# Start-up reordering: PE warm-up matmuls, an earlier third weight load, deferred RMS statistics, and a two-bank first input projection

A Trainium2 kernel in Tile, reviewed for correctness before it was run.

## The reference

~~~python
import math, functools
import jax, jax.numpy as jnp
from jax import lax
import numpy as np
D_MODEL = 1024
BATCH = 1
SEQ = 512
DEPTH = 1
DEC_BATCH = 8
DEC_SEQ = 8
PAST_LEN = 4096
PAGE_SIZE = 128
P_DIM = 256
H_A = 4
DH_A = 64
E_A = 2 * DH_A
H_R = 4
K_R = 128
V_R = 128
HGRN_CHUNK = 32
Q_BLOCK = 128
N_GROUPS = 4
EXPERTS_PER_GROUP = 4
N_EXPERTS = N_GROUPS * EXPERTS_PER_GROUP
TOP_K = 2
D_EXPERT = 256
ROPE_THETA = 10000.0
EPS = 1e-6
NEG_INF = -1e30
ATT_WIDTH = H_A * E_A
REC_WIDTH = H_R * V_R
IN_WIDTHS = (2 * H_A * DH_A, 2 * H_A * DH_A, H_A * E_A, H_R * K_R, H_R * K_R, H_R * V_R, H_R * V_R, D_MODEL, D_MODEL)
D_IN = sum(IN_WIDTHS)
kernel_name = 'diffattn_hgrn2_hmoe_hybrid_step'
def _rmsnorm(x, g):
    xf = x.astype(jnp.float32)
    y = xf * lax.rsqrt(jnp.mean(xf * xf, axis=-1, keepdims=True) + EPS) * g.astype(jnp.float32)
    return y.astype(x.dtype)
def _rope(x, pos):
    half = DH_A // 2
    inv_freq = ROPE_THETA ** (-jnp.arange(half, dtype=jnp.float32) / half)
    ang = pos.astype(jnp.float32)[:, None] * inv_freq[None, :]
    cos = jnp.cos(ang)[:, None, None, :]
    sin = jnp.sin(ang)[:, None, None, :]
    xf = x.astype(jnp.float32)
    x1, x2 = xf[..., :half], xf[..., half:]
    return jnp.concatenate([x1 * cos - x2 * sin, x2 * cos + x1 * sin], axis=-1).astype(x.dtype)
def _online_softmax_update(carry, s, v):
    m, l, acc = carry
    m_new = jnp.maximum(m, s.max(-1))
    alpha = jnp.exp(m - m_new)
    p = jnp.exp(s - m_new[..., None])
    l = l * alpha + p.sum(-1)
    acc = acc * alpha[..., None] + jnp.einsum('bhcts,bshe->bhcte', p, v.astype(jnp.float32))
    return m_new, l, acc
def _attend_prompt(q, k, v):
    B, S = q.shape[:2]
    nb = S // Q_BLOCK
    scale = DH_A ** -0.5
    qb = q.reshape(B, nb, Q_BLOCK, H_A, 2, DH_A).transpose(1, 0, 2, 3, 4, 5)
    key_pos = jnp.arange(S)
    vf = v.astype(jnp.float32)
    def block(args):
        qi, start = args
        s = jnp.einsum('bthcd,bshcd->bhcts', qi, k).astype(jnp.float32) * scale
        q_pos = start + jnp.arange(Q_BLOCK)
        s = jnp.where(key_pos[None, :] <= q_pos[:, None], s, NEG_INF)
        p = jax.nn.softmax(s, axis=-1)
        return jnp.einsum('bhcts,bshe->bhcte', p, vf)
    o = lax.map(block, (qb, jnp.arange(nb) * Q_BLOCK))
    return o.transpose(1, 2, 3, 0, 4, 5).reshape(B, H_A, 2, S, E_A)
def _attend_sample(q, k_new, v_new, cache_k, cache_v, page_table, layer):
    B, T = q.shape[:2]
    scale = DH_A ** -0.5
    m0 = jnp.full((B, H_A, 2, T), NEG_INF, jnp.float32)
    l0 = jnp.zeros((B, H_A, 2, T), jnp.float32)
    a0 = jnp.zeros((B, H_A, 2, T, E_A), jnp.float32)
    def page_step(carry, pages):
        kp = cache_k[layer, pages]
        vp = cache_v[layer, pages]
        s = jnp.einsum('bthcd,bshcd->bhcts', q, kp).astype(jnp.float32) * scale
        return _online_softmax_update(carry, s, vp), None
    carry, _ = lax.scan(page_step, (m0, l0, a0), page_table.T)
    s = jnp.einsum('bthcd,bshcd->bhcts', q, k_new).astype(jnp.float32) * scale
    s = jnp.where(jnp.tril(jnp.ones((T, T), bool)), s, NEG_INF)
    m, l, acc = _online_softmax_update(carry, s, v_new)
    return acc / l[..., None]
def _hgrn2(q, f_logit, v, lb, s0):
    B, T = q.shape[:2]
    C = math.gcd(T, HGRN_CHUNK)
    n = T // C
    f = lb + (1.0 - lb) * jax.nn.sigmoid(f_logit.astype(jnp.float32))
    g = jnp.log(f)
    k = 1.0 - f
    def chunks(a):
        return a.astype(jnp.float32).reshape(B, n, C, H_R, a.shape[-1]).transpose(1, 0, 3, 2, 4)
    tril = jnp.tril(jnp.ones((C, C), bool))
    def step(S, xs):
        qc, kc, vc, gc = xs
        b = jnp.cumsum(gc, axis=2)
        qe = qc * jnp.exp(b)
        A = jnp.where(tril, jnp.einsum('bhtk,bhsk->bhts', qe, kc * jnp.exp(-b)), 0.0)
        o = jnp.einsum('bhts,bhsv->bhtv', A, vc) + jnp.einsum('bhtk,bhkv->bhtv', qe, S)
        b_last = b[:, :, -1:, :]
        S = jnp.exp(b_last[:, :, 0, :])[..., None] * S + jnp.einsum('bhsk,bhsv->bhkv', kc * jnp.exp(b_last - b), vc)
        return S, o
    S, o = lax.scan(step, s0.astype(jnp.float32), (chunks(q), chunks(k), chunks(v), chunks(g)))
    return o.transpose(1, 0, 3, 2, 4).reshape(B, T, H_R, V_R), S
def _hier_moe(h, w_rg, b_rg, w_re, b_re, w_gate, w_up, w_down):
    pg = jax.nn.softmax((h @ w_rg + b_rg).astype(jnp.float32), axis=-1)
    p_top, g_idx = lax.top_k(pg, 1)
    le = (h @ w_re + b_re).astype(jnp.float32).reshape(-1, N_GROUPS, EXPERTS_PER_GROUP)
    le = jnp.einsum('ng,nge->ne', jax.nn.one_hot(g_idx[:, 0], N_GROUPS, dtype=jnp.float32), le)
    v2, e_idx = lax.top_k(le, TOP_K)
    w2 = jax.nn.softmax(v2, axis=-1) * p_top
    expert_id = g_idx * EXPERTS_PER_GROUP + e_idx
    combine = jnp.einsum('nk,nke->ne', w2, jax.nn.one_hot(expert_id, N_EXPERTS, dtype=jnp.float32)).astype(h.dtype)
    y = jnp.zeros_like(h)
    for grp in range(N_GROUPS):
        sl = slice(grp * EXPERTS_PER_GROUP, (grp + 1) * EXPERTS_PER_GROUP)
        a = jnp.einsum('nd,edf->nef', h, w_gate[sl])
        u = jnp.einsum('nd,edf->nef', h, w_up[sl])
        hid = jax.nn.silu(a) * u * combine[:, sl, None]
        y = y + jnp.einsum('nef,efd->nd', hid, w_down[sl])
    return y
def _decoder_layer(i, x, p, pos, attend, s0, g_mix, w_in, lam, g_subln, lb_param, g_rec,
                   w_branch_a, w_branch_r, w_out, g_ffn, w_route_group, b_route_group,
                   w_route_expert, b_route_expert, w_exp_gate, w_exp_up, w_exp_down,
                   g_ple, w_ple_gate, w_ple):
    B, T, _ = x.shape
    h = _rmsnorm(x, g_mix[i])
    proj = h @ w_in[i]
    q_a, k_a, v_a, q_r, f_r, i_r, g_r, gate_a, gate_r = jnp.split(proj, list(np.cumsum(IN_WIDTHS)[:-1]), axis=-1)
    q_a = _rope(q_a.reshape(B, T, H_A, 2, DH_A), pos)
    k_a = _rope(k_a.reshape(B, T, H_A, 2, DH_A), pos)
    v_a = v_a.reshape(B, T, H_A, E_A)
    o2 = attend(q_a, k_a, v_a)
    lam_init = 0.8 - 0.6 * math.exp(-0.3 * i)
    lamf = lam[i].astype(jnp.float32)
    lam_val = jnp.exp(jnp.sum(lamf[0] * lamf[1])) - jnp.exp(jnp.sum(lamf[2] * lamf[3])) + lam_init
    od = (o2[:, :, 0] - lam_val * o2[:, :, 1]).transpose(0, 2, 1, 3)
    y_a = (_rmsnorm(od, g_subln[i]) * (1.0 - lam_init)).reshape(B, T, ATT_WIDTH).astype(x.dtype)
    lb = jnp.cumsum(jax.nn.softmax(lb_param.astype(jnp.float32), axis=0), axis=0)[i].reshape(H_R, K_R)
    o_r, s_new = _hgrn2(jax.nn.silu(q_r).reshape(B, T, H_R, K_R), f_r.reshape(B, T, H_R, K_R),
                        i_r.reshape(B, T, H_R, V_R), lb, s0)
    y_r = _rmsnorm(o_r, g_rec[i]) * jax.nn.silu(g_r.reshape(B, T, H_R, V_R).astype(jnp.float32))
    y_r = y_r.reshape(B, T, REC_WIDTH).astype(x.dtype)
    merged = jax.nn.sigmoid(gate_a) * (y_a @ w_branch_a[i]) + jax.nn.sigmoid(gate_r) * (y_r @ w_branch_r[i])
    x = x + merged @ w_out[i]
    hf = _rmsnorm(x, g_ffn[i]).reshape(B * T, D_MODEL)
    x = x + _hier_moe(hf, w_route_group[i], b_route_group[i], w_route_expert[i], b_route_expert[i],
                      w_exp_gate[i], w_exp_up[i], w_exp_down[i]).reshape(B, T, D_MODEL)
    hp = _rmsnorm(x, g_ple[i])
    x = x + jax.nn.sigmoid(hp @ w_ple_gate[i]) * (p[i] @ w_ple[i])
    return x, k_a, v_a, s_new
def setup_inputs(seed: int = 0) -> dict:
    key = jax.random.key(seed)
    ks = jax.random.split(key, 32)
    n_pages = PAST_LEN // PAGE_SIZE
    n_used = DEC_BATCH * n_pages
    n_phys = n_used + (n_used + 3) // 4
    f32 = jnp.float32
    def nrm(k, shape, scale):
        return jax.random.normal(k, shape, f32) * scale
    def gain(k, shape):
        return 1.0 + 0.02 * jax.random.normal(k, shape, f32)
    perm = jax.random.permutation(ks[7], n_phys)[:n_used]
    return {
        'x_prompt': nrm(ks[0], (BATCH, SEQ, D_MODEL), 1.0),
        'x_sample': nrm(ks[1], (DEC_BATCH, DEC_SEQ, D_MODEL), 1.0),
        'p_prompt': nrm(ks[2], (DEPTH, BATCH, SEQ, P_DIM), 1.0),
        'p_sample': nrm(ks[3], (DEPTH, DEC_BATCH, DEC_SEQ, P_DIM), 1.0),
        'cache_k': nrm(ks[4], (DEPTH, n_phys, PAGE_SIZE, H_A, 2, DH_A), 1.0),
        'cache_v': nrm(ks[5], (DEPTH, n_phys, PAGE_SIZE, H_A, E_A), 1.0),
        'state_hgrn': nrm(ks[6], (DEPTH, DEC_BATCH, H_R, K_R, V_R), 0.5),
        'page_table': perm.reshape(DEC_BATCH, n_pages).astype(jnp.int32),
        'g_mix': gain(ks[8], (DEPTH, D_MODEL)),
        'w_in': nrm(ks[9], (DEPTH, D_MODEL, D_IN), D_MODEL ** -0.5),
        'lam': nrm(ks[10], (DEPTH, 4, DH_A), 0.1),
        'g_subln': gain(ks[11], (DEPTH, E_A)),
        'lb_param': nrm(ks[12], (DEPTH + 1, H_R * K_R), 0.1),
        'g_rec': gain(ks[13], (DEPTH, V_R)),
        'w_branch_a': nrm(ks[14], (DEPTH, ATT_WIDTH, D_MODEL), ATT_WIDTH ** -0.5),
        'w_branch_r': nrm(ks[15], (DEPTH, REC_WIDTH, D_MODEL), REC_WIDTH ** -0.5),
        'w_out': nrm(ks[16], (DEPTH, D_MODEL, D_MODEL), D_MODEL ** -0.5),
        'g_ffn': gain(ks[17], (DEPTH, D_MODEL)),
        'w_route_group': nrm(ks[18], (DEPTH, D_MODEL, N_GROUPS), D_MODEL ** -0.5),
        'b_route_group': nrm(ks[19], (DEPTH, N_GROUPS), 0.01),
        'w_route_expert': nrm(ks[20], (DEPTH, D_MODEL, N_EXPERTS), D_MODEL ** -0.5),
        'b_route_expert': nrm(ks[21], (DEPTH, N_EXPERTS), 0.01),
        'w_exp_gate': nrm(ks[22], (DEPTH, N_EXPERTS, D_MODEL, D_EXPERT), D_MODEL ** -0.5),
        'w_exp_up': nrm(ks[23], (DEPTH, N_EXPERTS, D_MODEL, D_EXPERT), D_MODEL ** -0.5),
        'w_exp_down': nrm(ks[24], (DEPTH, N_EXPERTS, D_EXPERT, D_MODEL), D_EXPERT ** -0.5),
        'g_ple': gain(ks[25], (DEPTH, D_MODEL)),
        'w_ple_gate': nrm(ks[26], (DEPTH, D_MODEL, D_MODEL), D_MODEL ** -0.5),
        'w_ple': nrm(ks[27], (DEPTH, P_DIM, D_MODEL), P_DIM ** -0.5),
        'g_final': gain(ks[28], (D_MODEL,)),
    }
def reference(x_prompt, x_sample, p_prompt, p_sample, cache_k, cache_v, state_hgrn, page_table,
              g_mix, w_in, lam, g_subln, lb_param, g_rec, w_branch_a, w_branch_r, w_out, g_ffn,
              w_route_group, b_route_group, w_route_expert, b_route_expert, w_exp_gate, w_exp_up,
              w_exp_down, g_ple, w_ple_gate, w_ple, g_final):
    B, S = x_prompt.shape[:2]
    T = x_sample.shape[1]
    pos_p = jnp.arange(S, dtype=jnp.int32)
    pos_s = PAST_LEN + jnp.arange(T, dtype=jnp.int32)
    weights = (g_mix, w_in, lam, g_subln, lb_param, g_rec, w_branch_a, w_branch_r, w_out, g_ffn,
               w_route_group, b_route_group, w_route_expert, b_route_expert, w_exp_gate, w_exp_up,
               w_exp_down, g_ple, w_ple_gate, w_ple)
    s0_prompt = jnp.zeros((B, H_R, K_R, V_R), jnp.float32)
    xp, xs = x_prompt, x_sample
    kp_l, vp_l, sp_l, ks_l, vs_l, ss_l = [], [], [], [], [], []
    for i in range(DEPTH):
        attend_s = functools.partial(_attend_sample, cache_k=cache_k, cache_v=cache_v,
                                     page_table=page_table, layer=i)
        xp, kp, vp, sp = _decoder_layer(i, xp, p_prompt, pos_p, _attend_prompt, s0_prompt, *weights)
        xs, k_s, v_s, s_s = _decoder_layer(i, xs, p_sample, pos_s, attend_s, state_hgrn[i], *weights)
        kp_l.append(kp); vp_l.append(vp); sp_l.append(sp)
        ks_l.append(k_s); vs_l.append(v_s); ss_l.append(s_s)
    y_prompt = _rmsnorm(xp, g_final)
    y_sample = _rmsnorm(xs, g_final)
    return (y_prompt, y_sample, jnp.stack(kp_l), jnp.stack(vp_l), jnp.stack(sp_l),
            jnp.stack(ks_l), jnp.stack(vs_l), jnp.stack(ss_l))
_drawn_inputs = setup_inputs
def setup_inputs(seed=0):
    import zlib
    import numpy as np
    out = dict(_drawn_inputs(seed))
    spreads = {}
    factors = {'g_subln': 11.857,
     'g_rec': 11.33,
     'b_route_group': 14.384,
     'b_route_expert': 26.165,
     'g_ple': 64.0,
     'g_final': 7.445,
     'g_ffn': 3.487}
    for name, (base, spread) in spreads.items():
        noise = np.random.default_rng([zlib.crc32(name.encode()), seed]).standard_normal(out[name].shape)
        drawn = base * np.exp(spread * noise) if base else spread * noise
        out[name] = __import__('jax').numpy.asarray(drawn.astype(out[name].dtype))
    for name, factor in factors.items():
        out[name] = (out[name] * factor).astype(out[name].dtype)
    return out
~~~

## The kernel before

This version passed the check below.

Parts that the change does not touch are left out, as marked.

~~~python
from collections import defaultdict
from contextlib import ExitStack
import numpy as np
import concourse.bass as bass
import concourse.tile as tile
from concourse import mybir
F32 = mybir.dt.float32
F32R = mybir.dt.float32r
BF = mybir.dt.bfloat16
I32 = mybir.dt.int32
AF = mybir.ActivationFunctionType
ALU = mybir.AluOpType
AX = mybir.AxisListType
PSUM = bass.MemoryType.PSUM
D = 1024
SEQ = 512
NB = 8
T = 8
NT = SEQ + NB * T
HALF = NT // 2
PAST = 4096
PAGE = 128
NPG = PAST // PAGE
H = 4
DH = 64
E = 128
C = 32
EPS = 1e-6
NEG = -1e30
NE = 16
DE = 256
MAXOV = 8
NTL = NE + MAXOV
ISD = 0.125
LAM_INIT = 0.2
TOK = [(0, 128), (128, 128), (256, 128), (384, 128), (512, 64)]
def _consts():
    p = np.arange(128)
    c = {}
    pos = np.concatenate([np.arange(SEQ), np.tile(PAST + np.arange(T), NB)]).astype(np.float32)
# ... lines 41 to 72 left out
CONST = _consts()
CA = ["cos", "sin"]
CR = ["rep0", "rep1"]
CC = ["upper", "lane128", "iota128"]
CB = [k for k in CONST if k not in CA + CR + CC]
COFF = {}
# ... lines 79 to 83 left out
ORDER = [1, ("kv", 0), 2, ("kv", 1), 3, ("kv", 2), ("kv", 3), 1, ("r", 0), 1, ("r", 1), 1, ("r", 2), 2, ("r", 3)]
CAPS = {"F": 21, "G": 2}
NK = 3
NV = 5
VW = 1
KA = 4
KG = 5
NMR = 15
NHY = 2
NE2 = 1
PT = ("X", "Xo", "mro")
NPE = 2
PEV = 9
NMW = 10
NY = 3
YT = "Yo",
MPACE = 98, 1
HYS = 4, 7
NMX = 0
NX = 2
SWITCH = 0.0
HOP, HOP2, DLAT = 0.2, 0.2, 2.0
PA, PB = 0.066, 2050
PLO = []
STEP = "satsbxsmcssdsnhy"
NG = 5
# ... lines 110 to 120 left out
IN_ORDER, IN_COLS = _in_cols()
IN_AT = {x: i for i, x in enumerate(IN_ORDER)}
CHUNKS = [("in", i) for i in range(44)] + [("br", i) for i in range(6)]
CHUNKS += [("out", 0), ("br", 6), ("out", 1), ("br", 7)] + [("out", i) for i in range(2, 8)]
CH_AT = {x: i for i, x in enumerate(CHUNKS)}
SM = {}
# ... lines 127 to 130 left out
NSM = _o
# ... lines 132 to 141 left out
HORDER = _horder()
# ... lines 143 to 150 left out
class Engine:
    def __init__(self, k, eng, cost):
        self.k, self.eng, self.cost, self.clk, self.last = k, eng, cost, 0.0, None
    def __getattr__(self, name):
        f = getattr(self.eng, name)
        def g(*a, **kw):
# ... lines 157 to 162 left out
            else:
                hop = 0.0 if lane.eng is None else (0.0 if self is self.k.pe else 0.06) if lane.eng is self else HOP
                self.clk = max(self.clk, lane.t + hop) + self.cost(name, a, kw)
                if self is self.k.pe:
                    if self.last is not lane:
                        self.clk += SWITCH
                    self.last = lane
# ... lines 170 to 172 left out
def _cost_pe(name, a, kw):
# ... lines 174 to 177 left out
    if rhs.dtype == F32R:
        return 0.212 if m > 64 and n <= 128 else n / 2400 + 0.003
    if rhs.dtype == F32:
        if m <= 32:
# ... lines 182 to 184 left out
def _cost_dve(name, a, kw):
    n = _free(kw.get("in_", a[1]) if name.startswith("reduce") or name == "tensor_reduce" else a[0])
    if name == "tensor_scalar":
        return 0.07 + n * 0.00085
    if name == "scalar_tensor_tensor" and not isinstance(a[2], (int, float)):
        return 0.13 + n * 0.00104
    return 0.07 + n * (0.00104 if name != "reciprocal" else 0.0063)
# ... lines 192 to 197 left out
class Kern:
    def __init__(self, tc, a, o):
# ... lines 200 to 202 left out
        nc = self.nc = NC()
        nc.raw = r
        self.dma = Engine(self, None, None)
        nc.tensor = self.pe = Engine(self, r.tensor, _cost_pe)
# ... lines 207 to 217 left out
    def run_lanes(self, until=None):
        while self.lanes if until is None else any(e.t is None for e in until):
            ok = [l for l in self.lanes if self.can(l)]
            if not ok:
# ... lines 222 to 236 left out
    def can(self, l):
        w = l.wait
        if w is None:
            return True
        if isinstance(w, Event):
            if w.t is None:
                return False
            l.t = max(l.t, w.t)
            l.wait = None
            return True
        if callable(w):
            return w() is not None
        return self.used[w[0]] + (w[1]() if callable(w[1]) else w[1]) <= self.cap[w[0]]
    def pick(self, *tags, n=1):
        def f():
            for t in tags:
                if (t[-1] == "o" if self.inner else t[-1] != "o" or self.fev.t is not None):
                    if self.used.get(t, 0) + n <= self.cap.get(t, 0) - (0 if self.gapev.t is None else self.mres if t == "mr" else self.hres if t == "H" else 0):
                        return t
            return None
# ... lines 257 to 265 left out
    def pool(self, st, name, tags, **kw):
        p = st.enter_context(self.tc.tile_pool(name=name, bufs=1, **kw))
# ... lines 268 to 270 left out
    def tl(self, tag, shape, dt=F32):
        self.n += 1
        self.take(tag)
        return self.pools[tag].tile(list(shape), dt, name=f"{tag}_{self.n}", tag=tag, bufs=self.bufs[tag])
    def f(self, dt=F32, w=NT):
        return self.tl("F", [128, w], dt)
    def t(self, pool, shape, dt=F32, tag=None):
        self.n += 1
        return pool.tile(list(shape), dt, name=f"{tag}_{self.n}", tag=tag)
    def small(self, shape, dt=F32, tag="sm"):
        self.n += 1
        w = int(np.prod(shape[1:]))
        return (self.pQ if w > 32 else self.pS).tile(list(shape), dt, name=f"{tag}_{self.n}", tag=f"{tag}{w}", bufs=8 if tag == "sm" and w <= 16 else 4 if tag == "oh" else 1 if tag in ("al", "w", "wx", "d") else 2)
# ... lines 284 to 286 left out
    def aside(self, f):
# ... lines 288 to 290 left out
        return e
    def split(self, hi, lo, src):
        self.nc.scalar.copy(hi, src)
        self.nc.vector.tensor_tensor(lo, src, hi.bitcast(F32), op=ALU.subtract)
    def rstd(self, ss, n, shape):
        nc = self.nc
        self.n += 1
        w = int(np.prod(shape[1:]))
        x, ti, y, tm = (self.pS.tile(list(shape), d, name=f"{t}_{self.n}", tag=f"{t}{w}", bufs=4)
# ... lines 300 to 330 left out
            ix = self.t(self.pR, [128, 128], I32, nm)
            nc.vector.tensor_copy(ix, t2)
            setattr(self, nm, ix)
            self.free("F", 2)
        self.free("F")
    def setup_rest(self):
        nc, a = self.nc, self.a
        lam = self.t(self.pR, [128, 4, DH], F32, "pgt")
        nc.gpsimd.dma_start(lam.rearrange("p a b -> p (a b)"), a["lam"].rearrange("(o a) b -> o (a b)", o=1).to_broadcast([128, 4 * DH]))
        ls = self.t(self.pK, [128, 2], F32, "ls")
        scr = self.small([128, DH])
        for i in range(2):
            nc.vector.scalar_tensor_tensor(scr, lam[:, 2 * i], 1.0, lam[:, 2 * i + 1], op0=ALU.mult, op1=ALU.mult,
                                           accum_out=ls[:, i:i + 1])
        nc.scalar.activation(ls, ls, AF.Exp)
        yield
        nlam = self.t(self.pK, [128, 1], F32, "nlam")
        nc.vector.scalar_tensor_tensor(nlam, ls[:, 1:2], -LAM_INIT, ls[:, 0:1], op0=ALU.add, op1=ALU.subtract)
        self.nlam = nlam
        coef = self.t(self.pK, [128, 1], F32, "coef")
        one = self.small([128, 1])
        nc.vector.tensor_scalar(one, nlam, -1.0, None, op0=ALU.add)
        nc.vector.tensor_scalar(coef, self.cb("codd"), one, 1.0, op0=ALU.mult, op1=ALU.add)
        self.coef = coef
        lb = self.smalls[:, SM["lb"][0]:SM["lb"][0] + 8].rearrange("p (a h) -> p a h", a=2)
        yield
        w = self.t(self.pK, [128, 4, 4], F32, "lbw")
        nc.vector.tensor_tensor(w[:, 0], lb[:, 0], lb[:, 1], op=ALU.max)
        nc.vector.tensor_tensor(w[:, 1], lb[:, 0], w[:, 0], op=ALU.subtract)
        nc.vector.tensor_tensor(w[:, 2], lb[:, 1], w[:, 0], op=ALU.subtract)
        nc.scalar.activation(w[:, 1:3], w[:, 1:3], AF.Exp)
        yield
        nc.vector.tensor_tensor(w[:, 2], w[:, 2], w[:, 1], op=ALU.add)
        nc.vector.reciprocal(w[:, 2], w[:, 2])
        nc.vector.tensor_tensor(w[:, 3], w[:, 1], w[:, 2], op=ALU.mult)
        fc = self.t(self.pK, [128, 4, 4], F32, "fc")
        nc.vector.tensor_scalar(fc[:, 0], w[:, 3], 0.5, 0.5, op0=ALU.mult, op1=ALU.add)
        nc.vector.tensor_scalar(fc[:, 1], w[:, 3], -0.5, 0.5, op0=ALU.mult, op1=ALU.add)
        nc.vector.tensor_scalar(fc[:, 2], fc[:, 1], -1.0, None, op0=ALU.mult)
        nc.vector.tensor_scalar(fc[:, 3], fc[:, 0], -1.0, 1.0, op0=ALU.mult, op1=ALU.add)
        self.fc = fc
        hg = self.t(self.pK, [128, 1], F32, "hgrec")
        nc.vector.tensor_scalar(hg, self.smalls[:, SM["g_rec"][0]:SM["g_rec"][0] + 1], 0.5, None, op0=ALU.mult)
        self.hgrec = hg
        self.gsub = self.smalls[:, SM["g_subln"][0]:SM["g_subln"][0] + 1]
    def lane_start(self):
        nc, a = self.nc, self.a
        self.smalls = self.t(self.pK, [128, NSM], F32, "smalls")
        e0 = self.aside(lambda: nc.sync.dma_start(self.smalls, a["smalls"]))
        ones = self.t(self.pK, [128, 128], F32, "ones")
        nc.raw.vector.memset(ones, 1.0)
        nc.raw.scalar.activation(self.small([128, 1]), ones[:, 0:1], AF.Exp)
        self.ones = ones
        self.xh, self.xl = [], []
        xr, ar = [], []
        for k in range(8):
            x = self.f()
            ar.append(self.aside(lambda: nc.sync.dma_start(x, a["xT"][:, k, :])))
            xr.append(x)
            if k == 0:
                self.issue_w(0)
                self.issue_w(1)
        self.set(self.go)
        ncb = sum(COFF[k][1] for k in CB)
        self.constb = self.t(self.pK, [128, ncb], F32, "constb")
        nc.sync.dma_start(self.constb, a["constb"])
        self.set(self.cbev)
        self.lane.t = 0.0
        pss = self.tl("aux", [128, 8])
        def square(k):
            nc.scalar.activation(xr[k], xr[k], AF.Square)
        def add(k):
            nc.vector.tensor_tensor(xr[k - 1], xr[k - 1], xr[k], op=ALU.add)
        for k in range(8):
            self.lane.t = max(self.lane.t, ar[k], e0)
            yield
            hl = self.tl("H", [128, 2, NT], F32R)
            h, l = hl[:, 0], hl[:, 1]
            g = self.smalls[:, k:k + 1]
            def parts():
                nc.scalar.activation(h, xr[k], AF.Copy, scale=g)
                if k:
                    self.aside(lambda: square(k - 1))
                nc.vector.scalar_tensor_tensor(l, xr[k], g, h.bitcast(F32), op0=ALU.mult, op1=ALU.subtract)
                self.set(self.xev[k])
                if k and k % 2 == 0:
                    self.aside(lambda: add(k - 1))
            e = self.aside(parts)
            self.xh.append(h)
            self.xl.append(l)
        self.lane.t = e
        yield
        square(7)
        add(7)
        yield
        for i, (t0, n) in enumerate(TOK):
            for k in range(0, 8, 2):
                nc.tensor.matmul(pss[:n, i:i + 1], xr[k][:, t0:t0 + n], ones[:, 0:1], start=k == 0, stop=k == 6)
        self.free("F", 8)
        sums = self.small([128, 5])
        nc.vector.memset(sums, 1.0)
        nc.vector.tensor_copy(sums[:, :4], pss[:, :4])
        nc.vector.tensor_copy(sums[:64, 4:5], pss[:64, 4:5])
        self.free("aux")
        r = yield from self.rstd(sums, D, [128, 5])
        prb = [self.tl("aux", [128, 512]), self.tl("aux", [128, 512])]
        rb = self.t(self.pJ, [128, NT], F32, "rb")
        dgs = []
        for i, (t0, n) in enumerate(TOK):
            dg = self.f(w=128)
            nc.vector.tensor_scalar(dg, self.cb("ident"), r[:, i:i + 1], None, op0=ALU.mult)
            dgs.append(dg)
        yield
        for i, (t0, n) in enumerate(TOK):
            nc.tensor.matmul(prb[i // 4][:, (i % 4) * 128:(i % 4) * 128 + n], ones[:n, :], dgs[i][:n, :n], start=True, stop=True)
        nc.vector.tensor_copy(rb[:, :512], prb[0])
        nc.vector.tensor_copy(rb[:, 512:], prb[1][:, :64])
        self.free("F", 5)
        self.free("aux", 2)
        self.rb = rb
        self.set(self.rbev)
    def lane_setup(self):
        yield self.cbev
        self.setup_pages()
        self.set(self.kvgo)
        yield self.rbev
        yield from self.setup_rest()
        self.set(self.setev)
    def issue_w(self, j):
        i, c = j // 2, slice(j % 2 * 512, j % 2 * 512 + 512)
        raw = self.tl("raw", [128, 512])
        src = self.a["w_" + CHUNKS[i][0]][CHUNKS[i][1]]
        e = self.aside(lambda: self.nc.sync.dma_start(raw, src[:, c]))
        self.wraw.append(raw)
        self.wrev[j].t = e
    def lane_wdma(self):
        nc = self.nc
        yield self.go
        for j in range(2, 120):
            yield ("raw", 1)
            self.issue_w(j)
            if j == 3:
                self.cosT, self.sinT = self.f(), self.f()
                nc.gpsimd.dma_start(self.cosT, self.a["consta"][:, 0])
                nc.gpsimd.dma_start(self.sinT, self.a["consta"][:, 1])
    def lane_wsplit(self):
        for i in range(60):
            yield self.wrev[2 * i]
            kind, j = CHUNKS[i]
            if kind != "out" or j not in HYS:
                yield ("hi", 1)
                yield ("lo", 1)
                hi, lo = self.tl("hi", [128, 1024], F32R), self.tl("lo", [128, 1024], F32R)
            else:
                yield self.midev
                yield ("Hy", 2)
                hi, lo = self.tl("Hy", [128, 1024], F32R), self.tl("Hy", [128, 1024], F32R)
            self.wsp.append((hi, lo))
            for c in range(2):
                yield self.wrev[2 * i + c]
                sl = slice(c * 512, c * 512 + 512)
                self.split(hi[:, sl], lo[:, sl], self.wraw[2 * i + c])
                self.free("raw")
                self.set(self.wev[2 * i + c])
    def in_proj(self, i):
        nc = self.nc
        sl = [slice(0, HALF), slice(HALF, NT)]
        c = CH_AT["in", i]
        yield self.wev[2 * c]
        hi, lo = (x.rearrange("p (k c) -> p k c", k=8) for x in self.wsp[c])
        z, late = None, []
        gate = IN_ORDER[i][0] in ("gg", "ga")
        for n in range(2):
            yield ("in", 1)
            ps = self.tl("in", [128, 512])
            for k in range(8):
                if i == 0 and n == 0:
                    yield self.xev[k]
                if k == 4:
                    yield self.wev[2 * c + 1]
                yield
                nc.tensor.matmul(ps[:, :HALF], hi[:, k], self.xh[k][:, sl[n]], start=k == 0, stop=False)
                nc.tensor.matmul(ps[:, :HALF], hi[:, k], self.xl[k][:, sl[n]], start=False, stop=False)
                nc.tensor.matmul(ps[:, :HALF], lo[:, k], self.xh[k][:, sl[n]], start=False, stop=k == 7)
            if n == 0:
                if gate and i < 44 - KG:
                    yield ("G", 1)
                    z = self.tl("G", [128, NT])
                else:
                    yield self.more(1)
                    z = self.f()
            if i < 2 and self.rbev.t is None:
                self.aside(lambda: nc.vector.tensor_copy(z[:, sl[n]], ps[:, :HALF]))
                late.append(n)
            else:
                if i == 2 and n == 0:
                    yield self.rbev
                e = self.aside(lambda: nc.vector.tensor_tensor(z[:, sl[n]], ps[:, :HALF], self.rb[:, sl[n]], op=ALU.mult))
            self.free("in")
        self.free("hi")
        self.free("lo")
        if late:
            self.spawn(self.lane_late(i, z, sl[late[0]].start, sl[late[-1]].stop), 3)
        elif gate:
            def spill():
                nc.scalar.activation(z, z, AF.Tanh, scale=0.5)
                if i < 44 - KG:
                    nc.scalar.dma_start(self.g_d[i], z)
            if i >= 44 - KG:
                m = IN_ORDER[i][1]
                self.gt[1, m] = z
                self.gev[1, m].t = self.aside(spill)
                return
            self.gsev[i].t = self.aside(spill)
            self.free("G")
            return
        self.z[i] = z
        if not late:
            self.zev[i].t = e
    def lane_late(self, i, z, a, b):
        yield self.rbev
        self.nc.vector.tensor_tensor(z[:, a:b], z[:, a:b], self.rb[:, a:b], op=ALU.mult)
        self.set(self.zev[i])
    def lane_main(self):
        for i in range(44):
            yield from self.in_proj(i)
        self.free("H", 8)
        self.set(self.inev)
        yield from self.branches()
        yield from self.out_second()
    def lane_gates(self):
        yield self.gatego
        for b in (1, 0):
            for m in range(8):
                if b and IN_AT["gg", m] >= 44 - KG:
                    continue
                yield ("F", 4 if self.midev.t is None else 1 + 2 * (1 - b))
                g = self.f()
                i = IN_AT["gg" if b else "ga", m]
                yield self.gsev[i]
                self.gev[b, m].t = self.aside(lambda: self.nc.gpsimd.dma_start(g, self.g_d[i]))
# ... lines 572 to 583 left out
    def rope(self, x, c0, c1, sh):
        nc = self.nc
        rot = self.rot[:, :_free(x)]
        rv = rot if sh is None else rot.rearrange("p (h n) -> p h n", h=sh)
        tab = lambda t: t[:, c0:c1] if sh is None else t[:, None, c0:c1].to_broadcast([128, sh, c1 - c0])
        for i in range(4):
            j = i ^ 1
# ... lines 591 to 594 left out
    def lane_qkv(self):
# ... lines 596 to 611 left out
        for dh in range(2):
            yield ("aux", 1)
            p = self.tl("aux", (128, 4, 64))
            nc.tensor.matmul(p, rp[:, dh * 128:dh * 128 + 128], qs.rearrange("p h n -> p (h n)"), start=True, stop=True)
            nc.vector.tensor_copy(self.qrep[:, :, dh], p)
            self.free("aux")
# ... lines 618 to 640 left out
    def lane_attn(self):
# ... lines 642 to 648 left out
        for h in range(4):
            yield self.hev[h]
            for qb in range(4):
# ... lines 652 to 657 left out
                for c in range(2):
                    nc.tensor.matmul(s2[c][:, :n], self.z[h][64 * c:64 * c + 64, qb * 128:qb * 128 + 128],
                                     self.z[IN_AT["k", h]][64 * c:64 * c + 64, :n], start=True, stop=True)
                pc = (p0[qb % 2], p1)
                for c in range(2):
# ... lines 663 to 677 left out
    def lane_mid(self, waits, st):
        for w in waits:
            yield w
        st.close()
        if NHY:
            self.pool(self.ca, "pB", {"Hy": NHY})
        self.pool(self.ctx, "pX", {"mr": NMR}, side="right")
        self.pT = self.c1.enter_context(self.tc.tile_pool(name="pT", bufs=1, side="right"))
# ... lines 686 to 689 left out
    def new_tokens(self):
# ... lines 691 to 702 left out
        for h in range(4):
            for b in range(NB):
                nc.tensor.matmul(sn[32 * h:32 * h + 32, b], qz[h // 2][:, h % 2, b], self.kss[:, h, b * T:b * T + T],
                                 start=True, stop=True)
        s = self.t(self.pR, [128, 64], F32, "pns")
        sv = s.rearrange("p (b t) -> p b t", b=NB)
        nc.vector.tensor_tensor(sv, sn, self.cb("ncausal")[:, None, :].to_broadcast([128, NB, T]), op=ALU.add)
        self.free("aux")
        self.free("raw2", 2)
        st = self.stn = self.t(self.pR, [128, 2 * NB], F32, "pnst")
        nc.vector.reduce_max(st[:, :NB], sv, axis=AX.X)
        nc.vector.tensor_tensor(sv, sv, st[:, :NB, None].to_broadcast([128, NB, T]), op=ALU.subtract)
        nc.scalar.activation(s, s, AF.Exp, scale=ISD)
        nc.vector.reduce_sum(st[:, NB:], sv, axis=AX.X)
        yield ("aux", 1)
        pt = self.tl("aux", [64, 128])
# ... lines 719 to 740 left out
    def lane_scores(self):
        nc = self.nc
        self.sm = [self.t(self.pR, [128, 5], F32, f"stm{i}") for i in range(3)]
        self.sl = [self.t(self.pR, [128, 5], F32, f"stl{i}") for i in range(3)]
        self.ptz = [self.t(self.pR, [128, 2, 4, 4, 2, 16], F32, f"ptz{i}") for i in range(2)]
        for x in self.ptz:
# ... lines 747 to 751 left out
        for u in range(4 * NB):
            b, q = u // 4, u % 4
            if q == 0 and b > 2:
                yield self.finev[b - 3]
            if q == 2 and b + 1 < NB:
                self.query(b + 1)
            qbd = self.qbd[b].rearrange("p x a n -> p x (a n)")
# ... lines 759 to 767 left out
            yield
            m, l = self.sm[b % 3][:, q:q + 1], self.sl[b % 3][:, q:q + 1]
            nb = self.small([128, 1])
            nc.vector.reduce_max(m, sc.rearrange("p j n -> p (j n)"), axis=AX.X)
# ... lines 772 to 787 left out
    def lane_values(self):
        nc = self.nc
        acc = self.tl("acc", [128, 4, 128])
        nc.raw.vector.memset(acc, 0.0)
        self.ob = []
        for u in range(4 * NB):
# ... lines 794 to 796 left out
            for j in range(4):
                yield self.vev[4 * u + j]
                vs = self.vs_[(4 * u + j) // VW][:, j % VW].rearrange("p (y h e) -> p y h e", y=2, h=4)
                for y in range(2):
                    for h in range(4):
                        nc.tensor.matmul(acc[32 * h:32 * h + 32, q], pt[:, j % 2, 2 * y + j // 2, h], vs[:, y, h],
                                         start=j == 0 and y == 0, stop=j == 3 and y == 1)
                if j % VW == VW - 1:
                    self.free("V")
# ... lines 806 to 822 left out
    def finish_batch(self, b):
# ... lines 824 to 826 left out
        bm = self.small([64, 128])
        sm, sl = self.sm[b % 3], self.sl[b % 3]
        xm, xt = self.xm, self.small([128, 32])
        nc.vector.tensor_copy(sm[:, 4:5], self.stn[:, b:b + 1])
        nc.vector.tensor_copy(sl[:, 4:5], self.stn[:, NB + b:NB + b + 1])
        nc.vector.reduce_max(xm[:, 0:1], sm, axis=AX.X)
        nc.vector.transpose(xt, xm)
# ... lines 834 to 845 left out
        for h in range(4):
            nc.tensor.matmul(pn[32 * h:32 * h + 32], bm[:, 32 * h:32 * h + 32], self.vs[:, h], start=True, stop=True)
        self.aside(lambda: nc.scalar.copy(on, pn))
        self.free("aux")
        yield
        dr = self.small([128, 1])
        nc.vector.scalar_tensor_tensor(w, al, 1.0, sl, op0=ALU.mult, op1=ALU.mult, accum_out=dr)
        yield ("aux", 1)
        pd = self.tl("aux", [128, 1])
        nc.tensor.matmul(pd, self.cb("msum"), dr, start=True, stop=True)
        den = self.small([128, 1])
        nc.vector.reciprocal(den, pd)
# ... lines 858 to 908 left out
    def branches(self):
        nc = self.nc
        sl = [slice(0, HALF), slice(HALF, NT)]
        self.mg = []
        bank = 0
        for b in (1, 0):
            for m in range(8):
                i = CH_AT["br", (1 - b) * 4 + m // 2]
                yield self.wev[2 * i + 1]
                hi, lo = (x.rearrange("p (m k c) -> p m k c", m=2, k=4)[:, m % 2] for x in self.wsp[i])
                yield self.gev[b, m]
                g, gr = self.gt[b, m], self.gt[1, m]
                for n in range(2):
                    tag = "in" if self.midev.t is None else ("in", "in", "sc")[bank % 3]
                    bank += 1
                    yield (tag, 1)
                    ps = self.tl(tag, [128, 512])
                    for k in range(4):
                        yield self.yev[b, k]
                        yh, yl = self.ysp[b, k][:, 0], self.ysp[b, k][:, 1]
                        nc.tensor.matmul(ps[:, :HALF], hi[:, k], yh[:, sl[n]], start=k == 0, stop=False)
                        nc.tensor.matmul(ps[:, :HALF], hi[:, k], yl[:, sl[n]], start=False, stop=False)
                        nc.tensor.matmul(ps[:, :HALF], lo[:, k], yh[:, sl[n]], start=False, stop=k == 3)
                    self.aside(lambda: nc.vector.scalar_tensor_tensor(g[:, sl[n]], g[:, sl[n]], 1.0, ps[:, :HALF], op0=ALU.add, op1=ALU.mult))
                    self.free(tag)
                if m % 2:
                    self.free("hi")
                    self.free("lo")
                if b == 0:
                    yield ("F", 2)
# ... lines 939 to 949 left out
    def rows_setup(self):
        nc, a = self.nc, self.a
        W = self.tt
# ... lines 953 to 961 left out
        nc.vector.tensor_copy(cbf[:, 0], self.cb("upper"))
        nc.vector.tensor_copy(cbf[:, 1], self.ones)
        self.upper_b, self.ones_b = cbf[:, 0], cbf[:, 1]
        self.io64 = W("io64", 4)
# ... lines 966 to 1032 left out
    def lane_mdma(self):
        yield self.plev
        for i, key in enumerate(HORDER):
            if i < NMR + 2:
                yield self.wrev[min(119, MPACE[0] + int(i * MPACE[1]))]
# ... lines 1038 to 1047 left out
    def lane_msplit(self, keys):
        yield self.gapev
        for key in keys:
            yield from self.wsplit(key, True)
    def lane_mx(self, tiles):
        nc = self.nc
# ... lines 1054 to 1071 left out
    def run(self):
        tc, nc = self.tc, self.nc
        EV = lambda n: [Event() for _ in range(n)]
        self.pools = {}
        self.go, self.kvgo, self.rbev, self.qev, self.newev, self.slev, self.slev2, self.ovev, self.kvend = EV(9)
        self.xev, self.wrev, self.wev, self.zev, self.kev, self.vev = EV(8), EV(120), EV(120), EV(44), EV(128), EV(128)
        self.xev1, self.hev, self.accev, self.finev, self.ptev = EV(10), EV(4), EV(NB), EV(NB), EV(4 * NB)
        self.cbev, self.midev, self.setev, self.inev, self.gatego, self.outev, self.plev, self.gapev, self.pwev, self.growev = EV(10)
        self.mgev, self.brev, self.x1ev, self.yrev = EV(8), EV(16), EV(5), EV(4)
        self.fe = {}
        self.dispev, self.mres, self.hres, self.nbank = Event(), NPE, 1, 0
        self.lgev, self.fev, self.inner, self.mwt, self.xt = EV(5), Event(), False, {}, {}
        self.qbd = {}
        self.pev, self.pc, self.hpev, self.hp, self.y = EV(16), [], EV(4), {}, {}
# ... lines 1086 to 1091 left out
        self.xgev, self.xsev, self.hidev = EV(NTL), EV(NTL), EV(NTL)
        tiles = list(range(NE + 1))
        with ExitStack() as ctx:
            self.ctx = ctx
            ctx.enter_context(tc.manual_schedule())
            one = lambda st, name, **k: st.enter_context(tc.tile_pool(name=name, bufs=1, **k))
            self.pK, self.pS = one(ctx, "pK"), one(ctx, "pS")
            dram = one(ctx, "dr", space=bass.MemoryType.DRAM)
            self.hf_d = dram.tile([NT, D + 2], F32, name="hf_d")
            self.g_d = dram.tile([44, 128, NT], F32, name="g_d")
            self.y_d = dram.tile([NTL * 128, D], F32, name="y_d")
# ... lines 1103 to 1106 left out
            self.pJ = one(self.ca, "pJ")
            self.pool(self.ca, "pA", {**CAPS, "raw": 3, "hi": 2, "lo": 2})
            self.pR, self.pQ = one(ck, "pR"), one(ck, "pQ")
            self.pool(ck, "pKV", {"K": NK, "V": NV, "P": 1, "pt": 2, "ob": 2, "raw2": 3, "S": 5})
            mid, gap, alls = [self.inev], [], []
            lanes = [(self.lane_start(), 0), (self.lane_wdma(), 0), (self.lane_kv(), 0), (self.lane_setup(), 0),
# ... lines 1113 to 1116 left out
                     (self.lane_main(), 2), (self.lane_out(), 0), (self.lane_ple(), 0)]
            for k, (g, w) in enumerate(lanes):
                e = self.spawn(g, k)
                alls.append(e)
# ... lines 1121 to 1136 left out
    def lane_pv(self):
        nc = self.nc
        for h in range(4):
            ss = self.small([128, 4], F32, "pss")
            for qb in range(4):
                yield self.pev[4 * h + qb]
# ... lines 1143 to 1184 left out
    def lane_hprep(self):
# ... lines 1186 to 1190 left out
        for h in range(4):
# ... lines 1192 to 1201 left out
            nc.vector.tensor_scalar(kk, z, col(2), col(3), op0=ALU.mult, op1=ALU.add)
            for sl, c, n in chunks:
                f0 = f[:, sl].rearrange("p (n c) -> p n c", c=c)[:, :, 0:1]
                nc.vector.tensor_copy(self.d1[:, sl].rearrange("p (n c) -> p n c", c=c)[:, :, 0:1], f0)
                nc.vector.memset(f0, 0.0)
            eb = z
# ... lines 1208 to 1213 left out
            ebx = self.t(self.pR, [128, 16 + NB], F32, f"ebx{h % 2}")
            for j, (sl, c, n) in enumerate(chunks):
                v = lambda x: x[:, sl].rearrange("p (n c) -> p n c", c=c)
                nc.vector.tensor_copy(ebx[:, 16 * j:16 * j + n], v(eb)[:, :, c - 1])
                nc.vector.tensor_tensor(v(kd), v(ke), v(eb)[:, :, c - 1:c].to_broadcast([128, n, c]), op=ALU.mult)
# ... lines 1219 to 1235 left out
    def lane_hblocks(self):
        nc = self.nc
        for h in range(4):
# ... lines 1239 to 1247 left out
            for blk in range(4):
# ... lines 1249 to 1253 left out
                pa = self.tl("aux", [128, 128])
                nc.tensor.matmul(pa, ke[:, b0:b0 + 128], qe[:, b0:b0 + 128], start=True, stop=True)
                nc.tensor.matmul(pu, kt[:, b0:b0 + 128], im, start=True, stop=True)
                at = self.at[blk % 2]
                nc.vector.copy_predicated(at, self.cb("amask").bitcast(I32), pa)
                self.free("aux")
                st = []
                for j in range(4):
                    st.append(s)
                    sn = self.tl("S", [128, 128])
                    if s is None:
                        nc.vector.tensor_copy(sn, pu[:, j])
                    else:
# ... lines 1267 to 1271 left out
                po = self.tl("aux", [128, 128])
                nc.tensor.matmul(po, at, it[:, b0:b0 + 128], start=True, stop=False, skip_group_check=True)
                for j in range(4):
                    if st[j] is not None:
                        nc.tensor.matmul(po[32 * j:32 * j + 32], qe[:, b0 + 32 * j:b0 + 32 * j + 32], st[j], start=False,
                                         stop=True, skip_group_check=True)
                        self.free("S")
                self.aside(lambda: nc.scalar.copy(y[:, b0:b0 + 128], po))
                self.free("aux")
            self.aside(lambda: nc.sync.dma_start(self.o["sp"][:, h], s))
            self.free("S")
            yield ("aux", 1)
            pa = self.tl("aux", [64, 64])
            nc.tensor.matmul(pa, ke[:, SEQ:], qe[:, SEQ:], start=True, stop=True)
            nc.vector.copy_predicated(self.at8, self.cb("amask8")[:64].bitcast(I32), pa)
            self.free("aux")
# ... lines 1288 to 1294 left out
            pos = self.tl("aux", [128, 128])
            nc.tensor.matmul(pos[:64], self.at8, its, start=True, stop=False, skip_group_check=True)
            for g in range(2):
                nc.vector.tensor_tensor(kdm, kts[:, None, :].to_broadcast([64, 4, 128]),
# ... lines 1299 to 1301 left out
                for b in range(4):
                    nc.tensor.matmul(pos[32 * g:32 * g + 32], self.qem[:, 4 * g + b], s0[g][:, b], start=False, stop=True,
                                     skip_group_check=True)
                yield ("aux", 1)
                pu = self.tl("aux", (128, 4, 128))
                for b in range(4):
                    nc.tensor.matmul(pu[:, b], kdm[:, b], its, start=True, stop=True)
                for b in range(4):
                    e = 16 + 4 * g + b
# ... lines 1311 to 1345 left out
            self.held -= 1
            if self.held == 0 and h < 3:
                self.sure["hgrn"] = 3
    def tt(self, tag, *shape, dt=F32):
        return self.t(self.pT, [128, *shape], dt, tag)
    def lane_dispatch(self):
        nc, W = self.nc, self.tt
        V = nc.vector
# ... lines 1354 to 1387 left out
        pr = self.tl("aux", (128, 5, 16))
        nc.tensor.matmul(pr.rearrange("p i e -> p (i e)"), self.upper_b, mb.rearrange("p i e -> p (i e)"), start=True, stop=False, skip_group_check=True)
        for j in range(4):
            nc.tensor.matmul(pr[:, j + 1:], self.ones_b, bc(mb[:, j:j + 1], 4 - j, 16), start=False, stop=j == 3, skip_group_check=True)
        R, r = W("R", 2, 5, 16), W("r", 10)
        V.tensor_tensor(R, oh, bc(pr[:, None], 2, 5, 16), op=ALU.mult)
# ... lines 1394 to 1414 left out
        self.slots = self.t(self.pK, [128, NTL], I32, "slots")
        lo = W("lo", 16)
        V.tensor_copy(lo, pi[:, 0:16])
        V.scalar_tensor_tensor(self.slots[:, 0:16], pi[:, 16:32], 128.0, lo, op0=ALU.mult, op1=ALU.add)
        self.free("aux")
        self.set(self.slev)
# ... lines 1421 to 1494 left out
    def mload(self, key):
        a = self.a
        pg = key[0] == "pg"
        w = self.pick(*(("mr", "mro") if pg else ("H", "mr", "mx", "mro") if self.gapev.t is not None else ("mr", "H")))
        yield w
        tag = w()
# ... lines 1501 to 1512 left out
    def lane_tail(self, moe):
# ... lines 1514 to 1551 left out
        def low(i, h, p):
            n, g = TOK[i][1], slice(4 * h, 4 * h + 4)
            nc.vector.tensor_tensor(xs[i][:, 1, g, :n], p[:, :, :n], xs[i][:, 0, g, :n].bitcast(F32), op=ALU.subtract)
            self.free("sc")
        def mul(i, j, k0, k1):
            n = TOK[i][1]
            if k0 == 0:
# ... lines 1559 to 1741 left out
    def lane_ple(self):
# ... lines 1743 to 1754 left out
        self.set(self.pwev)
    def ple_mul(self, i, raw, rp, tag):
        nc, (t0, n) = self.nc, TOK[i]
        b = ("in", "sc")[i % 2]
# ... lines 1759 to 1776 left out
    def lane_gap(self, waits):
# ... lines 1778 to 1782 left out
        self.set(self.gapev)
    def wsplit(self, key, pool=False):
        nc = self.nc
        yield self.mrev[key]
# ... lines 1787 to 1806 left out
    def lane_moe(self, tiles, keys):
# ... lines 1808 to 1810 left out
        xs, xr, ps, hid, hs, y, yt, count = {}, {}, {}, {}, {}, {}, {}, [0]
        def sp():
            if todo and self.mrev[todo[0]].t is not None and self.pick("mw", "mwo", *(("mx", "mr") if todo[0][0] == "pg" else ()), n=2)() is not None:
                count[0] += 1
# ... lines 1815 to 1958 left out
OUTS = {"y": (NT, D), "k": (NT, 512), "v": (NT, 512), "sp": (128, 4, 128), "ss": (128, 4, NB, 128)}
# ... lines 1960 to 1966 left out
def kernel(**inputs):
# ... lines 1968 to 1971 left out
    a = {k: nc.dram_tensor(f"in_{k}", v.shape, mybir.dt.from_np(v.dtype), kind="ExternalInput").ap() for k, v in arrays.items()}
    o = {k: nc.dram_tensor(f"out_{k}", v, F32, kind="ExternalOutput").ap() for k, v in OUTS.items()}
# ... lines 1974 to 1978 left out
~~~

## The change

The change shortens the start of the kernel. Two dummy fp32 matmuls run while the first loads are in flight, a third half-chunk of `w_in` is requested before the constants, and the first projection consumes each activation slice for both token halves at once, in two PSUM banks. The squares and sums for the mixing RMS norm move behind the first two weight chunks, so that they no longer delay the activation and weight splits. Up to three projections may now finish before the row scale exists and are scaled afterwards by `lane_late`.

~~~diff
--- before.py
+++ after.py
@@ -372,16 +372,25 @@
         hg = self.t(self.pK, [128, 1], F32, "hgrec")
         nc.vector.tensor_scalar(hg, self.smalls[:, SM["g_rec"][0]:SM["g_rec"][0] + 1], 0.5, None, op0=ALU.mult)
         self.hgrec = hg
         self.gsub = self.smalls[:, SM["g_subln"][0]:SM["g_subln"][0] + 1]
+    def warm(self, n):
+        nc = self.nc
+        x, p = self.f(w=512), self.tl("aux", [128, 512])
+        nc.raw.vector.memset(x, 1.0)
+        for _ in range(n):
+            nc.raw.tensor.matmul(p, self.ones, x, start=True, stop=True)
+        self.free("F")
+        self.free("aux")
     def lane_start(self):
         nc, a = self.nc, self.a
         self.smalls = self.t(self.pK, [128, NSM], F32, "smalls")
         e0 = self.aside(lambda: nc.sync.dma_start(self.smalls, a["smalls"]))
         ones = self.t(self.pK, [128, 128], F32, "ones")
         nc.raw.vector.memset(ones, 1.0)
         nc.raw.scalar.activation(self.small([128, 1]), ones[:, 0:1], AF.Exp)
         self.ones = ones
+        self.warm(2)
         self.xh, self.xl = [], []
         xr, ar = [], []
         for k in range(8):
             x = self.f()
@@ -389,15 +398,15 @@
             xr.append(x)
             if k == 0:
                 self.issue_w(0)
                 self.issue_w(1)
+        self.issue_w(2)
         self.set(self.go)
         ncb = sum(COFF[k][1] for k in CB)
         self.constb = self.t(self.pK, [128, ncb], F32, "constb")
         nc.sync.dma_start(self.constb, a["constb"])
         self.set(self.cbev)
         self.lane.t = 0.0
-        pss = self.tl("aux", [128, 8])
         def square(k):
             nc.scalar.activation(xr[k], xr[k], AF.Square)
         def add(k):
             nc.vector.tensor_tensor(xr[k - 1], xr[k - 1], xr[k], op=ALU.add)
@@ -408,22 +417,22 @@
             h, l = hl[:, 0], hl[:, 1]
             g = self.smalls[:, k:k + 1]
             def parts():
                 nc.scalar.activation(h, xr[k], AF.Copy, scale=g)
-                if k:
-                    self.aside(lambda: square(k - 1))
                 nc.vector.scalar_tensor_tensor(l, xr[k], g, h.bitcast(F32), op0=ALU.mult, op1=ALU.subtract)
                 self.set(self.xev[k])
-                if k and k % 2 == 0:
-                    self.aside(lambda: add(k - 1))
             e = self.aside(parts)
             self.xh.append(h)
             self.xl.append(l)
         self.lane.t = e
-        yield
-        square(7)
-        add(7)
-        yield
+        yield self.wev[3]
+        for k in range(8):
+            square(k)
+            if k % 2:
+                self.aside(lambda: add(k))
+            yield
+        yield ("aux", 1)
+        pss = self.tl("aux", [128, 8])
         for i, (t0, n) in enumerate(TOK):
             for k in range(0, 8, 2):
                 nc.tensor.matmul(pss[:n, i:i + 1], xr[k][:, t0:t0 + n], ones[:, 0:1], start=k == 0, stop=k == 6)
         self.free("F", 8)
@@ -465,12 +474,12 @@
         self.wrev[j].t = e
     def lane_wdma(self):
         nc = self.nc
         yield self.go
-        for j in range(2, 120):
+        for j in range(3, 120):
             yield ("raw", 1)
             self.issue_w(j)
-            if j == 3:
+            if j == 5:
                 self.cosT, self.sinT = self.f(), self.f()
                 nc.gpsimd.dma_start(self.cosT, self.a["consta"][:, 0])
                 nc.gpsimd.dma_start(self.sinT, self.a["consta"][:, 1])
     def lane_wsplit(self):
@@ -499,32 +508,44 @@
         yield self.wev[2 * c]
         hi, lo = (x.rearrange("p (k c) -> p k c", k=8) for x in self.wsp[c])
         z, late = None, []
         gate = IN_ORDER[i][0] in ("gg", "ga")
+        def mul(p, k):
+            for w, x, st, sp in ((hi, self.xh, k == 0, False), (lo, self.xh, False, False), (hi, self.xl, False, k == 7)):
+                for n, ps in p:
+                    nc.tensor.matmul(ps[:, :HALF], w[:, k], x[k][:, sl[n]], start=st, stop=sp)
+        both = []
+        if i == 0:
+            yield ("in", 2)
+            both = [self.tl("in", [128, 512]) for _ in range(2)]
+            for k in range(8):
+                yield self.xev[k]
+                if k == 4:
+                    yield self.wev[1]
+                mul(list(enumerate(both)), k)
         for n in range(2):
-            yield ("in", 1)
-            ps = self.tl("in", [128, 512])
-            for k in range(8):
-                if i == 0 and n == 0:
-                    yield self.xev[k]
-                if k == 4:
-                    yield self.wev[2 * c + 1]
-                yield
-                nc.tensor.matmul(ps[:, :HALF], hi[:, k], self.xh[k][:, sl[n]], start=k == 0, stop=False)
-                nc.tensor.matmul(ps[:, :HALF], hi[:, k], self.xl[k][:, sl[n]], start=False, stop=False)
-                nc.tensor.matmul(ps[:, :HALF], lo[:, k], self.xh[k][:, sl[n]], start=False, stop=k == 7)
+            if both:
+                ps = both[n]
+            else:
+                yield ("in", 1)
+                ps = self.tl("in", [128, 512])
+                for k in range(8):
+                    if k == 4:
+                        yield self.wev[2 * c + 1]
+                    yield
+                    mul([(n, ps)], k)
             if n == 0:
                 if gate and i < 44 - KG:
                     yield ("G", 1)
                     z = self.tl("G", [128, NT])
                 else:
                     yield self.more(1)
                     z = self.f()
-            if i < 2 and self.rbev.t is None:
+            if i < 3 and self.rbev.t is None:
                 self.aside(lambda: nc.vector.tensor_copy(z[:, sl[n]], ps[:, :HALF]))
                 late.append(n)
             else:
-                if i == 2 and n == 0:
+                if i < 4 and n == 0:
                     yield self.rbev
                 e = self.aside(lambda: nc.vector.tensor_tensor(z[:, sl[n]], ps[:, :HALF], self.rb[:, sl[n]], op=ALU.mult))
             self.free("in")
         self.free("hi")
~~~

## The check

The check is the build for the chip, then a run in the instruction-level simulator with its race detector on. The run must end, and the outputs must be finite and agree with the reference within bounds. The ways it can end:

A. it passes
B. a data race: two accesses to the same memory (SBUF, PSUM or DRAM) that nothing orders, a PSUM bank conflict among them
C. a semaphore race: a wait that different increments can meet, or an increment or clear that is not ordered with a wait and can change what the wait sees
D. deadlock or hang: instructions wait on each other for ever, whether the build finds the cycle, the simulator stops, or the run times out
E. NaN or inf turns up in an output or on the way
F. wrong values: finite, but they differ from the reference by more than the check allows
G. a read of memory that was never written or still holds another tile's data, or an access out of bounds
H. the build refuses the kernel: no space, an operand or instruction that the hardware rules do not allow, or a check of the builder such as low-precision accumulation
I. the chip stops the program with an error

## The review, before the run

**Weight stream.** `lane_start` calls `issue_w(0)`, `issue_w(1)`, then `issue_w(2)` before `self.set(self.go)`. `lane_wdma` now starts at `range(3, 120)`. `wraw` is therefore still appended in order 0, 1, 2, 3…, and no half is loaded twice or skipped. The pool has `"raw": 3`, so the three unguarded takes fill it exactly. Half 3 waits on `("raw", 1)` until half 0 is split.

**New wait `yield self.wev[3]`.** This is the place that deserves the least trust, since it could close a cycle. `wev[3]` needs chunk 1 split, which needs the second `hi`/`lo` slot (cap 2 each) and half 3 loaded. Half 3 needs only the split of half 0. None of these needs `rb` or the end of `in_proj(0)`. In the other direction, `in_proj(0)` needs `xev` (set before the wait) and `wev[0..1]`. Chunk 2 needs the slots freed by `in_proj(0)`. Only `in_proj(3)` insists on `rbev`. There is no cycle.

**Late scaling.** `lane_attn` reads `self.z[h]` as q for heads 0–3, so projections 0–3 are q and not gates. This matters because the `if late:` branch skips the gate spill and would leave `gsev` unset. Raising the bound to `i < 3` stays inside q. If `rbev` is set between the halves, `late == [0]`. `lane_late` then scales only columns 0–287, and the second half is scaled directly. `zev` is set only after both. For i = 3, the condition `i < 4 and n == 0` forces the wait before `self.rb` is read.

**Two-bank projection.** `yield ("in", 2)` needs two `in` banks. The cap is not shown, but the rotation `("in", "in", "sc")` in `branches` fits two, and nothing else holds `in` at that point. Each half has its own tile, and PSUM tiles are padded to a bank. As the Trainium skill's PSUM page states, a start flag clears bits only in its own bank, so the interleaved groups do not disturb each other. Start falls on `hi*xh` at k = 0 and stop on `hi*xl` at k = 7, which is now the last term. All three products are present for all eight k. Each tile is freed once, in the n loop.

**Sums of squares.** `parts` reads `xr[k]` for both `h` and `l` before any `square(k)`. `add(k)` runs for k = 1, 3, 5, 7 into `xr[k-1]`, after both squares. The matmuls read `xr[0,2,4,6]`, as before. `aside` runs its lambda at once, as its returned time shows, so the captured `k` is correct.

**aux bank.** `warm` takes and frees one bank. `pss` is now taken behind `yield ("aux", 1)`, and its first matmul starts a fresh group. The two `prb` takes remain unguarded, but the q consumers of `aux` wait for `zev`, which follows `rbev`. The new code holds `aux` for less time than the old.

**Warm-up operands.** `ones` and `x` are both memset before use. A 512-column fp32 output is exactly one bank. The result is never read, and `p` receives finite values. The raw calls skip only the cost model, as existing raw memsets do, and Tile still orders slot reuse.

**F slots.** The `F` slots before the `xr` release are at most 8 `xr`, 2 tables, 4 z and 3 page temporaries, or 17 of 21. The five `dg` tiles come after `self.free("F", 8)`.

**cosT/sinT at j == 5.** Half 5 needs only half 2 split. Rope needs `zev`, hence `rbev`, hence `wev[3]` and the whole rstd chain, so the attributes exist by then. This rests on the lane picker running the ready `lane_wdma`, whose clock is early.

**Numerics.** Only the order of fp32 accumulation changes. A flipped expert choice would need a near tie in the router.

A 88%, B 1%, C 1%, D 4%, E 0.5%, F 2%, G 1%, H 2%, I 0.5%

Forecast: A.

## The result

The version passed the check. It also gave the right result on a Trainium2 chip.

## Which parts matter

Each of these was run through the same check:

- the change without its part at lines 384 to 393 (from `self.xh, self.xl = [], []`) of the kernel before: was refused by the build ("RuntimeError: lanes stuck: [('lane_start', <kernel.Event object at 0x7f0a56690eb0>), ('lane_wdma', ('raw', 1)), ('lane_kv', ('K', 1)), ('lane_setup', <kernel.Event object at 0x7f0a7ed5a990>), ('lane_wsplit', <kernel.Event object at 0x7f0a5664e850>), ('lane_zero', <kernel.Event object at 0x7f0a5669aa80>), ('lane_scores', <kernel.Event object at 0x7f0a567f8e90>), ('lane_values', <kernel.Event object at 0x7f0a56699ae0>), ('lane_batches', <kernel.Event object at 0x7f0a567f8fc0>), ('lane_dispatch', <kernel.Event object at 0x7f0a5669b2a0>), ('lane_route', <ker")
- the change without its part at lines 469 to 514 (from `for j in range(2, 120):`) of the kernel before: gave wrong values ("output 0 (1, 512, 1024): relative error 1.398e+00 (under 2e-2 is asked for); farthest at (0, 456, 359): 22.418994903564453 for -27.248830795288086 / output 1 (8, 8, 1024): relative error 1.335e+00 (under 2e-2 is asked for); farthest at (6, 1, 641): 17.977291107177734 for -29.808109283447266 / output 2 (1, 1, 512, 4, 2, 64): relative error 1.415e+00 (under 2e-2 is asked for); farthest at (0, 0, 113, 0, 0, 2): 3.241642951965332 for -3.7007529735565186")

## Why

The change moves one weight request between two functions and reorders the start of the kernel. It holds because the moved request keeps its place in the sequence and the new waits close no cycle.

**The third half-chunk.** `lane_start` now calls `self.issue_w(2)` before `self.set(self.go)`, and `lane_wdma` starts at `for j in range(3, 120):`. `issue_w` appends each tile to `wraw`, while `lane_wsplit` reads by index, `self.wraw[2 * i + c]`. List position and half number must therefore agree. The two runs with a part left out show two ways of breaking this.
- Without the part from line 384, whose line range also takes in the call `self.warm(2)`, `issue_w(2)` is gone while the loop still begins at 3, so `wrev[2]` is never set. In code order `lane_start` comes first, then `lane_wdma`, then `lane_wsplit`. `lane_wsplit` waits on an event, which fits `wrev[2]`. `lane_wdma` waits on `('raw', 1)`, because halves 3, 4 and 5 fill the three `raw` slots. `lane_start` waits on an event, which fits `wev[3]`. The build reports "lanes stuck".
- Without the part from line 469, which by its line range (to 514) also undoes the two-bank loop, `range(2, 120)` requests half 2 again. `wraw[3]` then holds half 2, and each later index holds the half before its own. Nothing blocks and the values shown are finite, but the errors shown are near 1.4, output 2 (the prompt keys) among them.

**`yield self.wev[3]`.** Chunk 1 takes the second `hi`/`lo` pair, and half 3 needs only the `raw` slot that half 0 frees. Neither needs `rbev`, which `lane_start` sets later. With two pairs, chunk 5 needs the pair that projection 3 frees, and projection 3 waits for `rbev`. A wait on `wev[10]` or `wev[11]` here would therefore close a cycle (not run).

**Late scaling.** The bounds `i < 3` and `i < 4 and n == 0` move together. Had the second stayed at `i == 2`, projection 3 could read `self.rb` before it was set (not run). `lane_attn` reads `self.z[h]` for four heads, so the first four projections are not gates and skip no spill.

**Two-bank projection.** Each half has its own `in` tile. `start` falls on the first product at k = 0, and `stop` on `hi` times `xl` at k = 7, the new last term. Had `stop` stayed on the `lo` product, the group would have been marked ended one matmul early (not run).

**Squares in place.** All eight `parts` are issued before the first `square(k)`, so `h` and `l` are taken from the unsquared input. `add` runs at odd k into `xr[k - 1]`, and the sum reads `xr[0, 2, 4, 6]`.

**Not settled.** Neither left-out run isolates `warm`, the new wait, the late bounds or the two-bank loop, since the index fault explains each failure by itself. The event addresses in the tool text carry no names, so tying them to `wrev[2]` and `wev[3]` is a reading of the code. No timing is shown.

## On a chip

The result states that the version also gave the right values on a Trainium2 chip, so correctness there is not left open for the run made. Whether the warm-up pays is not shown: the Trainium skill's page "TensorE: Matmul & The Clock Gate" says the array runs at half clock until about 3.4 µs of sustained activity, and nothing above measures how long the two dummy matmuls last.

## The review in hindsight

The forecast was right. The deciding step was the weight-stream paragraph, which paired `self.issue_w(2)` with `range(3, 120)` and concluded that "no half is loaded twice or skipped". The two left-out runs contain those two cases, one skipped half and one loaded twice, though each part left out also holds other lines of the change.

The review gave the least trust to `yield self.wev[3]` and closed it by tracing slots: `hi`/`lo` and `raw` on one side, `rbev` on the other. That argument stands, though no run tests the wait by itself. It could have said how much margin remained: by the `hi`/`lo` slots, the cycle first appears at chunk 5.

Two closings rest on less than their wording suggests. The claim that "nothing else holds `in` at that point" and the count of 17 of 21 `F` slots both depend on lines that are left out. The passing build bears them out as far as it matters, but not the exact numbers.

## What to carry to other kernels

When one item of an indexed stream moves out of a loop into an earlier prologue, check the prologue and the loop bound as a pair. A missing item can stall the build, while a doubled item can shift every later index and give finite wrong values with no stall. Where the consumer indexes a list that the producer appends to, count that position and item number still agree.
